# A change to a kernel

A Trainium2 kernel in Tile. Each change is traced through the code before it is run; then its result is given, and at the end why.

## The inputs

From the reference program:

~~~python
D_MODEL = 1024
BATCH = 1
SEQ = 512
DEPTH = 1
HEAD_DIM = 64
NSA_HEADS = 8
NSA_KV = 2
SWA_HEADS = 8
SWA_KV = 1
CMP_STRIDE = 16
CMP_LEN = 2 * CMP_STRIDE
CMP_HIDDEN = 256
SEL_LEN = 64
SEL_TOPN = 16
SEL_LOCAL = 2
NSA_WINDOW = 512
SWA_WINDOW = 128
Q_BLOCK = 128
D_FF = 2816
ROPE_THETA = 10000.0
RMS_EPS = 1e-6
FFN_HALF = 0.5
NEG_INF = -1e30
FORCE = 1e9
NSA_Q_W = NSA_HEADS * HEAD_DIM
NSA_KV_W = NSA_KV * HEAD_DIM
NSA_GATE_W = 3 * NSA_HEADS
SWA_Q_W = SWA_HEADS * HEAD_DIM
SWA_KV_W = SWA_KV * HEAD_DIM
IN_WIDTHS = (NSA_Q_W, NSA_KV_W, NSA_KV_W, NSA_KV_W, NSA_KV_W, NSA_KV_W, NSA_KV_W, NSA_GATE_W,
             SWA_Q_W, SWA_KV_W, SWA_KV_W, D_MODEL, D_MODEL)
kernel_name = 'hybrid_nsa_swa_sink_macaron'
_drawn_inputs = setup_inputs
def setup_inputs(seed: int = 0) -> dict:
    key = jax.random.key(seed)
    ks = jax.random.split(key, 24)
    f32 = jnp.float32
    def w(k, shape, fan_in):
        return jax.random.normal(k, shape, f32) * fan_in ** -0.5
    def gain(k, shape):
        return 1.0 + 0.02 * jax.random.normal(k, shape, f32)
    w_in_width = sum(IN_WIDTHS)
    return {
        'x': jax.random.normal(ks[0], (BATCH, SEQ, D_MODEL), f32),
        'positions': jnp.broadcast_to(jnp.arange(SEQ, dtype=jnp.int32), (BATCH, SEQ)),
        'norm_ffn1': gain(ks[1], (DEPTH, D_MODEL)),
        'ffn1_gate': w(ks[2], (DEPTH, D_MODEL, D_FF), D_MODEL),
        'ffn1_up': w(ks[3], (DEPTH, D_MODEL, D_FF), D_MODEL),
        'ffn1_down': w(ks[4], (DEPTH, D_FF, D_MODEL), D_FF),
        'norm_mix': gain(ks[5], (DEPTH, D_MODEL)),
        'w_in': w(ks[6], (DEPTH, D_MODEL, w_in_width), D_MODEL),
        'cmp_pe_k': 0.1 * jax.random.normal(ks[7], (DEPTH, CMP_LEN, HEAD_DIM), f32),
        'cmp_k_w1': w(ks[8], (DEPTH, CMP_LEN * HEAD_DIM, CMP_HIDDEN), CMP_LEN * HEAD_DIM),
        'cmp_k_w2': w(ks[9], (DEPTH, CMP_HIDDEN, HEAD_DIM), CMP_HIDDEN),
        'cmp_pe_v': 0.1 * jax.random.normal(ks[10], (DEPTH, CMP_LEN, HEAD_DIM), f32),
        'cmp_v_w1': w(ks[11], (DEPTH, CMP_LEN * HEAD_DIM, CMP_HIDDEN), CMP_LEN * HEAD_DIM),
        'cmp_v_w2': w(ks[12], (DEPTH, CMP_HIDDEN, HEAD_DIM), CMP_HIDDEN),
        'swa_sinks': jax.random.normal(ks[13], (DEPTH, SWA_HEADS), f32),
        'w_branch_a': w(ks[14], (DEPTH, NSA_Q_W, D_MODEL), NSA_Q_W),
        'w_branch_b': w(ks[15], (DEPTH, SWA_Q_W, D_MODEL), SWA_Q_W),
        'w_out': w(ks[16], (DEPTH, D_MODEL, D_MODEL), D_MODEL),
        'norm_ffn2': gain(ks[17], (DEPTH, D_MODEL)),
        'ffn2_gate': w(ks[18], (DEPTH, D_MODEL, D_FF), D_MODEL),
        'ffn2_up': w(ks[19], (DEPTH, D_MODEL, D_FF), D_MODEL),
        'ffn2_down': w(ks[20], (DEPTH, D_FF, D_MODEL), D_FF),
        'norm_final': gain(ks[21], (D_MODEL,)),
    }
def setup_inputs(seed=0):
    import zlib
    import numpy as np
    out = dict(_drawn_inputs(seed))
    spreads = {}
    factors = {'norm_ffn1': 6.123,
     'norm_mix': 8.0,
     'cmp_pe_k': 8.0,
     'cmp_pe_v': 21.508,
     'swa_sinks': 64.0,
     'norm_ffn2': 7.318,
     'norm_final': 7.504}
    for name, (base, spread) in spreads.items():
        noise = np.random.default_rng([zlib.crc32(name.encode()), seed]).standard_normal(out[name].shape)
        drawn = base * np.exp(spread * noise) if base else spread * noise
        out[name] = jnp.asarray(drawn.astype(out[name].dtype))
    for name, factor in factors.items():
        out[name] = (out[name] * factor).astype(out[name].dtype)
    return out
~~~

## The kernel

This version passes the check below. Parts that the changes do not touch are left out, as marked.

~~~python
import math
from contextlib import ExitStack
from itertools import chain
import concourse.bass as bass
import concourse.tile as tile
from concourse import mybir
from concourse._compat import with_exitstack
F32 = mybir.dt.float32
F32R = mybir.dt.float32r
I32 = mybir.dt.int32
AF = mybir.ActivationFunctionType
OP = mybir.AluOpType
AX = mybir.AxisListType
S = 512
D = 1024
KD = D // 128
DFF = 2816
NF = DFF // 128
EPS = 1e-6
THIRDS = ((0, 8), (8, 16), (16, 22))
# ... lines 21 to 26 stand in the diff
TWO_PI = 2 * math.pi
MAGIC = 1.5 * 2.0 ** 23
def parts(x):
    out = []
    for _ in range(3):
# ... lines 32 to 39 left out
def f32(ap):
    return ap.bitcast(F32)
class Weights:
    SLOTS = 4
    AHEAD = 2
    RAW = 4
    def __init__(self, tc, ctx):
        self.nc = tc.nc
        self.raw_pool = ctx.enter_context(tc.tile_pool(name="wraw", bufs=self.RAW))
        pool = ctx.enter_context(tc.tile_pool(name="wring", bufs=1))
        self.hi = pool.tile([128, self.SLOTS, 8, 128], F32R, name="whi")
        self.lo = pool.tile([128, self.SLOTS, 8, 128], F32R, name="wlo")
        self.blocks = []
# ... lines 53 to 58 stand in the diff
        while len(self.raw) <= n and len(self.raw) < len(self.blocks):
            ap, nk, ncol = self.blocks[len(self.raw)]
            t = self.raw_pool.tile([128, 8, 128], F32, name="raw")
            self.nc.sync.dma_start(t[:, :nk, :ncol], ap)
            self.raw.append(t)
    def prep(self, n):
        nc = self.nc
        while self.prepped <= n and self.prepped < len(self.blocks):
            i = self.prepped
            self.load(i + self.RAW - 1)
            _, nk, ncol = self.blocks[i]
            src = self.raw[i][:, :nk, :ncol]
# ... lines 71 to 77 stand in the diff
        self.prep(i + self.AHEAD)
        self.pos += 1
        s = i % self.SLOTS
        return self.hi[:, s], self.lo[:, s]
    def next_pair(self):
        i = self.pos
        assert i % 2 == 0
        self.prep(i + 1 + self.AHEAD)
        self.pos += 2
        s = i % self.SLOTS
        return self.hi[:, s:s + 2], self.lo[:, s:s + 2]
def flat(t):
    return t.rearrange("p a b -> p (a b)")
def dram(ap, offset, pattern):
    return bass.AP(tensor=ap.tensor, offset=ap.offset + offset, ap=pattern)
def cols(w, width, r0, nk, c0, n):
    return dram(w, r0 * width + c0, [[width, 128], [128 * width, nk], [1, n]])
# ... lines 95 to 98 left out
    def add(self, *gens):
        self.queue.extend(gens)
# ... lines 101 to 110 left out
    def until(self, n):
        while len(self.queue) > n:
            for _ in self.queue.pop(0):
                pass
@with_exitstack
def layer(ctx, tc, a, out, dbg=None):
    nc = tc.nc
    tensor, scalar, vector, gpsimd = nc.tensor, nc.scalar, nc.vector, nc.gpsimd
    const = ctx.enter_context(tc.tile_pool(name="const", bufs=1))
    main = ctx.enter_context(tc.tile_pool(name="main", bufs=1))
    psum = ctx.enter_context(tc.tile_pool(name="psum", bufs=2, space=bass.MemoryType.PSUM))
    W = Weights(tc, ctx)
# ... lines 123 to 132 stand in the diff
        tensor.matmul(out, lhsT, rhs, start=start, stop=stop)
# ... lines 134 to 142 stand in the diff
                W.plan(cols(a[f"ffn{n}_down"], D, f0 * 128, f1 - f0, d * 128, 128), f1 - f0)
    def plan_in(c0, n):
# ... lines 145 to 151 stand in the diff
    for n in ("cmp_k_w1", "cmp_v_w1"):
# ... lines 153 to 160 stand in the diff
        W.plan(cols(a["w_branch_a"], D, 0, 4, d * 128, 128), 4)
    for d in range(KD):
        plan_in(C_GA + d * 128, 128)
        plan_in(C_GB + d * 128, 128)
# ... lines 165 to 169 left out
    uh = main.tile([128, KD, S], F32R, name="uh")
    ul = main.tile([128, KD, S], F32R, name="ul")
    G = main.tile([128, 16, S], F32R, name="G")
# ... lines 173 to 178 stand in the diff
    vector.memset(mhalf, -0.5)
    gpsimd.affine_select(ident, ones, pattern=[[-1, 128]], compare_op=OP.is_equal, fill=0.0, base=0,
                         channel_multiplier=1)
# ... lines 182 to 187 left out
    tkc = const.tile([128, 4, 64], F32, name="tkc")
    tks = const.tile([128, 4, 64], F32, name="tks")
# ... lines 190 to 192 left out
    sink = const.tile([128, 2, 8], F32, name="sink")
    mask_n = const.tile([128, 512], F32, name="mask_n")
    mask_s = const.tile([128, 256], F32, name="mask_s")
    mask_c = const.tile([128, 4, 32], F32, name="mask_c")
    seen = const.tile([128, 1], F32, name="seen")
    fold = const.tile([128, 192], F32, name="fold")
    s2, fold_e, fold_o = fold[:, 64:128], fold[:, 64:192], fold[:, 0:128]
    def build_masks():
# ... lines 201 to 208 left out
        gpsimd.memset(mask_c, 0.0)
        gpsimd.affine_select(mask_c, mask_c, pattern=[[128, 4], [-16, 32]], compare_op=OP.is_ge, fill=BIG,
                             base=-31, channel_multiplier=1)
# ... lines 212 to 219 stand in the diff
        pc = p.tile([128, 1], I32, name="pc")
        vector.memset(pc, 0)
# ... lines 222 to 229 left out
        vector.tensor_tensor(ang, p5[:, :, None].to_broadcast([128, 5, 32]),
                             inv[:, None, :].to_broadcast([128, 5, 32]), op=OP.mult)
        def times_rounded(dst, src, by):
            vector.tensor_scalar(dst, src, by, MAGIC, op0=OP.mult, op1=OP.add)
# ... lines 234 to 252 stand in the diff
        vector.tensor_scalar(m, ang, -1.0, None, op0=OP.mult)
        vector.tensor_tensor(m, m, ang, op=OP.max)
        vector.tensor_scalar(m, m, -1.0, HALF_PI, op0=OP.mult, op1=OP.add)
        for c in (0, 32):
            scalar.activation(cos[:, :, c:c + 32], m, AF.Sin)
    def norm_in(d, norm):
        g = gains[:, norm, d:d + 1]
        scalar.activation(uh[:, d], h[:, d], AF.Identity, scale=g)
        vector.scalar_tensor_tensor(ul[:, d], h[:, d], g, f32(uh[:, d]), op0=OP.mult, op1=OP.subtract)
        square(d)
    def square(d):
# ... lines 264 to 270 stand in the diff
        ps = tbank()
        for t in range(4):
            mm(ps[:, 0, t:t + 1], sqacc[:, t * 128:(t + 1) * 128], ones[:, :1], True, True)
# ... lines 274 to 277 left out
        b = temp.tile([128, 4], F32, name="nb", bufs=1)
        vector.tensor_tensor(b, y, y, op=OP.mult)
        vector.tensor_tensor(b, b, v, op=OP.mult)
        vector.tensor_scalar(b, b, -0.5, 1.5, op0=OP.mult, op1=OP.add)
        col = temp.tile([128, 4], F32, name="rcol", bufs=1)
# ... lines 283 to 289 stand in the diff
        for t in range(4):
            mm(ps[:, t], ones, dg[:, t], True, True)
        scalar.copy(r_b, flat(ps))
    def mm3(ps, w, x, n):
        (wh, wl), (xh, xl) = w, x
        for k in range(n):
            mm(ps, wh[:, k], xh(k), k == 0, False)
            mm(ps, wh[:, k], xl(k), False, False)
# ... lines 298 to 323 stand in the diff
                vector.scalar_tensor_tensor(h[:, d], po, 0.5, h[:, d], op0=OP.mult, op1=OP.add)
                if third == 2:
                    after(d)
    with pool("temp1", 2) as temp, pool("start") as start:
# ... lines 328 to 330 left out
        for i, n in enumerate(("norm_ffn1", "norm_mix", "norm_ffn2", "norm_final")):
            nc.scalar.dma_start(rows[8 * i:8 * i + 8], dram(a[n], 0, [[128, 8], [1, 128]]))
# ... lines 333 to 358 stand in the diff
    with ExitStack() as mixing:
        temp = mixing.enter_context(pool("temp2"))
        qk = mixing.enter_context(pool("qk"))
        kv_stack = mixing.enter_context(ExitStack())
        kvp = kv_stack.enter_context(pool("kv"))
        ks_t = qk.tile([128, 2, S], F32R, name="ks_t")
        vs = qk.tile([128, 4, 128], F32R, name="vs")
        kc_t = qk.tile([128, 2, 64], F32R, name="kc_t")
        vc = qk.tile([32, 2, 128], F32R, name="vc")
        gate = qk.tile([128, 4, 24], F32, name="gate")
        nrow = qk.tile([128, 4], F32, name="nrow")
# ... lines 370 to 393 stand in the diff
                    for x in ("turn_a", "turn_b"))
            c = tc_[:, t0:t0 + nt, None, :].to_broadcast([128, nt, nh, 64])
            vector.tensor_tensor(o, src, c, op=OP.mult)
            for x, y in ((0, 32), (32, 0)):
                sn = ts_[:, t0:t0 + nt, None, x:x + 32].to_broadcast([128, nt, nh, 32])
                vector.tensor_tensor(b[..., x:x + 32], src[..., y:y + 32], sn, op=OP.mult)
            gpsimd.tensor_tensor(o, o, b, op=OP.add)
            return o
        def split_v(dst, src, t):
            scalar.activation(dst[..., 0:64], src, AF.Identity, scale=col[:, t:t + 1])
            vector.scalar_tensor_tensor(dst[..., 64:128], src, col[:, t:t + 1], f32(dst[..., 0:64]),
                                        op0=OP.mult, op1=OP.subtract)
        def twice(dst_h, dst_l, src, n):
            b = src[:, :, None, :].to_broadcast([src.shape[0], n, 2, 64])
            dh = dst_h.rearrange("p n (two d) -> p n two d", two=2)
            dl = dst_l.rearrange("p n (two d) -> p n two d", two=2)
            scalar.copy(dh, b)
            vector.tensor_tensor(dl, b, f32(dh), op=OP.subtract)
        def heads(ps, n=64):
            return ps.rearrange("p t (a d) -> p t a d", d=n)
        later = []
        def kv_done(ty, kd):
            def done(t0, ps):
                p = heads(ps)
                kk = rope(p[:, :, 0:2], t0, 2, 2, tkc, tks)
                for t in range(2):
                    twice(kd[:, t0 + t, :, 0], kd[:, t0 + t, :, 1], kk[:, t], 2)
                    split_v(v[:, ty, t0 + t], p[:, t, 2:4], t0 + t)
                if t0 == 2:
                    later.append(k_turn(ty, kd))
            return done
# ... lines 425 to 434 stand in the diff
                qq = rope(heads(ps), t0, 2, 4, tqc, tqs)
                ql = temp.tile([128, 2, 4, 128], F32R, name="ql")
                split(ql[..., 0:64], ql[..., 64:128], qq)
                later.append(q_turn(slot0 + t0, ql))
# ... lines 439 to 468 stand in the diff
                    pass
        def with_later(g):
            todo, later[:] = list(later), []
            for n, us in enumerate(g):
                yield us
                if n >= 2:
                    while todo:
                        try:
                            yield next(todo[0])
                            break
                        except StopIteration:
                            todo.pop(0)
            for x in todo:
                yield from x
        def compress_in(ix, kcv, blk):
            full = cmp_p.tile([128, 16, 64], F32, name="blk_f")
            vector.memset(full[:, :, 31:64:32], 0.0)
            for g in range(2):
                ps = tbank()
# ... lines 488 to 534 left out
                    kb = cmp_p.tile([64, 64], F32, name="kb")
# ... lines 536 to 553 left out
        with pool("cmp", side="right") as cmp_p:
            kcv = cmp_p.tile([128, 4, 4, 128], F32, name="kcv")
            kd0 = G[:, 4:8].rearrange("p t (g n c) -> p t g n c", g=2, n=2)
            blk = [G[:, i:i + 4].rearrange("p n (j c) -> p (n j) c", c=128) for i in (8, 12)]
            def kcv_done(t0, ps):
                for t in range(2):
                    p = heads(ps)[:, t]
                    scalar.activation(kcv[:, t0 + t].rearrange("p a (two d) -> p a two d", two=2),
                                      p[:, :, None, :].to_broadcast([128, 4, 2, 64]), AF.Identity,
# ... lines 563 to 569 stand in the diff
            next(g)
            norm_rows(col)
            vector.tensor_scalar(nrow, col, -1.0, None, op0=OP.mult)
            rb = col[:, :, None].to_broadcast([128, 4, 64])
            for t_k, t_q, base in ((tkc, tqc, cos), (tks, tqs, sin)):
# ... lines 575 to 661 stand in the diff
            for i in range(4):
# ... lines 663 to 689 stand in the diff
                u.least = lambda hd, h0=u.h0: sink[:, 1, h0 + hd:h0 + hd + 1]
# ... lines 691 to 763 stand in the diff
            def ml(k):
                return pts[:, k] if k < 4 else more[:, k - 4]
            for d in range(KD):
# ... lines 767 to 781 left out
            for d in range(KD):
                ps = acc(False)
                mm3(ps, W.next(), m_in, KD)
                vector.tensor_tensor(h[:, d], ps, h[:, d], op=OP.add)
# ... lines 786 to 800 stand in the diff
                scalar.activation(o_t[:, t], o_t[:, t], AF.Identity, scale=col[:, t:t + 1])
            else:
                vector.tensor_scalar(o_t[:, t], o_t[:, t], col[:, t:t + 1], None, op0=OP.mult)
# ... lines 804 to 824 left out
~~~

## The check

Each version is built for the chip and then run in the instruction-level simulator with its race detector on. The run must end, and the outputs must be finite and agree with the reference within bounds. A version can fail by a data race, a semaphore race, a deadlock, NaN or inf, wrong values, a read of memory that it has not written, or a refusal by the build. The simulator fills memory that was never written with NaN and refuses most reads of bytes that still belong to an earlier tile. Tile gives a tile its slot at its first write; tiles of one tag take their slots in the order in which the code first writes them, while other ready work may be reordered; a deadlock over slots is found when the kernel is built.

## Change 1, to the kernel above

~~~diff
--- before.py
+++ after.py
@@ -21,6 +21,7 @@
 WIN = 3992
 C_Q, C_KC, C_SLC, C_WIN, C_GATE, C_SQ, C_SK, C_GA, C_GB = 0, 512, 768, 1024, 1280, 1304, 1816, 1944, 2968
 BIG = 1e30
+FILL = 0.6
 TOP = 3e38
 PI = 3.1415925
 HALF_PI = math.pi / 2
@@ -53,6 +54,7 @@
         self.raw = []
         self.prepped = 0
         self.pos = 0
+        self.low = tc.nc.vector
     def plan(self, ap, nk, nc=128):
         self.blocks.append((ap, nk, nc))
     def load(self, n):
@@ -71,7 +73,7 @@
             hi = self.hi[:, i % self.SLOTS, :nk, :ncol]
             lo = self.lo[:, i % self.SLOTS, :nk, :ncol]
             nc.scalar.copy(hi, src)
-            nc.vector.tensor_tensor(lo, src, f32(hi), op=OP.subtract)
+            self.low.tensor_tensor(lo, src, f32(hi), op=OP.subtract)
             self.prepped += 1
     def next(self):
         i = self.pos
@@ -123,10 +125,10 @@
     ctx.enter_context(tc.manual_schedule())
     turn = [0]
     def acc(filler=True):
-        turn[0] ^= 1
-        return psum.tile([128, 512], F32, name="acc" if filler or turn[0] else "o")
-    def tbank():
-        return psum.tile([128, 4, 128], F32, name="tp")
+        turn[0] += 1
+        return psum.tile([128, 512], F32, name="acc" if filler else ("acc", "o", "s")[turn[0] % 3])
+    def tbank(dtype=F32):
+        return psum.tile([128, 4, 128], dtype, name="tp")
     def pool(name, bufs=1, side="left"):
         return tc.tile_pool(name=name, bufs=bufs, side=side, reuse_waits="tile")
     def mm(out, lhsT, rhs, start, stop):
@@ -134,9 +136,9 @@
     def split(hi, lo, src):
         scalar.copy(hi, src)
         vector.tensor_tensor(lo, src, f32(hi), op=OP.subtract)
-    def plan_ffn(n):
+    def plan_ffn(n, begun=0):
         for f0, f1 in THIRDS:
-            for f in range(f0, f1):
+            for f in range(max(f0, begun), f1):
                 for w in ("gate", "up"):
                     W.plan(cols(a[f"ffn{n}_{w}"], DFF, 0, KD, f * 128, 128), KD)
             for d in range(KD):
@@ -145,7 +147,7 @@
         for c in range(c0, c0 + n, 128):
             m = min(128, c0 + n - c)
             W.plan(cols(a["w_in"], WIN, 0, KD, c, m), KD, m)
-    plan_ffn(1)
+    plan_ffn(1, 2)
     plan_in(C_KC, 256)
     plan_in(C_SLC, 256)
     plan_in(C_WIN, 256)
@@ -153,8 +155,8 @@
         for r in range(2):
             for c in range(2):
                 W.plan(cols(a[n], 256, r * 1024, 8, c * 128, 128), 8)
-    plan_in(C_GATE, 24)
     plan_in(C_SK, 128)
+    plan_in(C_GATE, 128)
     plan_in(C_Q, 512)
     plan_in(C_SQ, 512)
     for d in range(KD):
@@ -173,6 +175,7 @@
     sqacc = main.tile([128, S], F32, name="sqacc")
     r_b = main.tile([128, S], F32, name="r_b")
     ident = const.tile([128, 128], F32, name="ident")
+    ident_r = const.tile([128, 128], F32R, name="ident_r")
     ones = const.tile([128, 128], F32, name="ones")
     mhalf = const.tile([128, 4], F32, name="mhalf")
     vector.memset(ones, 1.0)
@@ -212,8 +215,6 @@
         gpsimd.affine_select(seen, ones[:, :1], pattern=[[0, 1]], compare_op=OP.is_ge, fill=0.0, base=-31,
                              channel_multiplier=1)
         gpsimd.memset(fold, 0.0)
-        vector.tensor_copy(fold[0:64, 64:128], ident[0:64, 0:64])
-        vector.tensor_copy(fold[64:128, 64:128], ident[64:128, 64:128])
     def rope_tables(p):
         inv = p.tile([128, 32], F32, name="inv")
         nc.scalar.dma_start(inv, dram(a["inv_freq"], 0, [[0, 128], [1, 32]]))
@@ -234,19 +235,24 @@
             vector.tensor_scalar(dst, dst, MAGIC, None, op0=OP.subtract)
         def less(dst, f, part, src):
             vector.scalar_tensor_tensor(dst, f, -part, src, op0=OP.mult, op1=OP.add)
+        yield
         times_rounded(n, ang, 1.0 / 65536)
         less(ang, n, 65536.0, ang)
         times_rounded(k, ang, 1.0 / TWO_PI)
         times_rounded(q, n, WRAP / TWO_PI)
+        yield
         for part in TWO_PI_PARTS:
             less(ang, k, part, ang)
+        yield
         for part, c in zip(TWO_PI_PARTS, WRAP_PARTS):
             vector.tensor_scalar(m, n, c, None, op0=OP.mult)
             less(m, q, part, m)
             vector.tensor_tensor(ang, ang, m, op=OP.add)
+            yield
         times_rounded(w, ang, 1.0 / TWO_PI)
         for part in TWO_PI_PARTS:
             less(ang, w, part, ang)
+        yield
         vector.tensor_scalar(ang, ang, PI, -PI, op0=OP.min, op1=OP.max)
         scalar.activation(sin[:, :, 0:32], ang, AF.Sin, scale=-1.0)
         scalar.activation(sin[:, :, 32:64], ang, AF.Sin)
@@ -264,7 +270,7 @@
         if d == 0:
             gpsimd.tensor_tensor(sqacc, h[:, d], h[:, d], op=OP.mult)
         else:
-            sq = temp.tile([128, S], F32, name="sq", bufs=1)
+            sq = temp.tile([128, S], F32, name="turn_a", bufs=1)
             gpsimd.tensor_tensor(sq, h[:, d], h[:, d], op=OP.mult)
             gpsimd.tensor_tensor(sqacc, sqacc, sq, op=OP.add)
     def norm_col():
@@ -283,7 +289,7 @@
         vector.tensor_tensor(col, y, b, op=OP.mult)
         return col
     def norm_rows(col):
-        dg = temp.tile([128, S], F32, name="sq", bufs=1).rearrange("p (t c) -> p t c", t=4)
+        dg = sqacc.rearrange("p (t c) -> p t c", t=4)
         for t in range(4):
             vector.tensor_scalar(dg[:, t], ident, col[:, t:t + 1], None, op0=OP.mult)
         ps = tbank()
@@ -298,26 +304,32 @@
             mm(ps, wl[:, k], xh(k), False, k == n - 1)
     u_in = (lambda k: uh[:, k]), (lambda k: ul[:, k])
     g_in = (lambda k: G[:, k]), (lambda k: G[:, 8 + k])
-    def ffn(after):
+    def swiglu(pg, pu, j):
+        z = temp.tile([128, S], F32, name="z")
+        vector.tensor_tensor(z, pg, r_b, op=OP.mult)
+        s = temp.tile([128, S], F32, name="s")
+        scalar.activation(s, z, AF.Silu)
+        t = temp.tile([128, S], F32, name="t")
+        vector.tensor_tensor(t, pu, r_b, op=OP.mult)
+        g = temp.tile([128, S], F32, name="g")
+        vector.tensor_tensor(g, s, t, op=OP.mult)
+        split(G[:, j], G[:, 8 + j], g)
+    def ffn(after, begun=(), side=None):
         for third, (f0, f1) in enumerate(THIRDS):
-            for f in range(f0, f1):
+            for f in range(f0 + (len(begun) if f0 == 0 else 0), f1):
                 pg = acc(False)
                 mm3(pg, W.next(), u_in, KD)
-                if f == 0:
+                if f == len(begun):
                     col = norm_col()
                 pu = acc(False)
                 mm3(pu, W.next(), u_in, KD)
-                if f == 0:
+                if f == len(begun):
                     norm_rows(col)
-                z = temp.tile([128, S], F32, name="z")
-                vector.tensor_tensor(z, pg, r_b, op=OP.mult)
-                s = temp.tile([128, S], F32, name="s")
-                scalar.activation(s, z, AF.Silu)
-                t = temp.tile([128, S], F32, name="t")
-                vector.tensor_tensor(t, pu, r_b, op=OP.mult)
-                g = temp.tile([128, S], F32, name="g")
-                vector.tensor_tensor(g, s, t, op=OP.mult)
-                split(G[:, f - f0], G[:, 8 + f - f0], g)
+                    for j, b in enumerate(begun):
+                        swiglu(*b, j)
+                swiglu(pg, pu, f - f0)
+                if side is not None:
+                    next(side, None)
             for d in range(KD):
                 po = acc(False)
                 mm3(po, W.next(), g_in, f1 - f0)
@@ -333,26 +345,60 @@
         for i, n in enumerate(("cmp_pe_k", "cmp_pe_v")):
             nc.scalar.dma_start(rows[32 + 16 * i:48 + 16 * i], dram(a[n], 0, [[128, 16], [1, 128]]))
         nc.scalar.dma_start(posi[64:68], dram(a["positions"], 0, [[128, 4], [1, 128]]))
+        w_in0 = start.tile([128, KD, 2, 256], F32, name="w_in0")
         for c in range(4):
             nc.sync.dma_start(x[:, :, c * 256:(c + 1) * 256],
                               dram(a["x"], c * 256, [[D, 128], [128 * D, 4], [1, 256]]))
+            for i, n in enumerate(("ffn1_gate", "ffn1_up")):
+                nc.sync.dma_start(w_in0[:, 2 * c:2 * c + 2, i], cols(a[n], DFF, c * 256, 2, 0, 256))
         for i, n in enumerate(("cmp_k_w2", "cmp_v_w2")):
             nc.scalar.dma_start(w2[:, i], dram(a[n], 0, [[64, 128], [128 * 64, 2], [1, 64]]))
         nc.scalar.dma_start(sink[:, 0], dram(a["swa_sinks"], 0, [[0, 128], [1, 8]]))
         vector.tensor_copy(rows[64:68], posi[64:68])
+        vector.tensor_copy(ident_r, ident)
         ps = tbank()
         tensor.transpose(ps[:, 0, :68], rows[:68], ident[:68, :68])
         vector.tensor_copy(cols_c, ps[:, 0, :68])
-        vector.tensor_scalar(sink[:, 1], sink[:, 0], -1.0, None, op0=OP.mult)
-        for d in range(KD):
+        begun = [[acc(False) for _ in range(2)] for _ in range(2)]
+        def x_in(d):
             ps = tbank()
             for t in range(4):
                 tensor.transpose(ps[:, t], x[:, t, d * 128:(d + 1) * 128], ident)
             vector.tensor_copy(h[:, d], flat(ps))
             norm_in(d, 0)
-        build_masks()
-        rope_tables(start)
-        ffn(lambda d: norm_in(d, 1))
+            src = w_in0[:, d].rearrange("p m (f c) -> p f m c", f=2)
+            hi, lo = (w[:, :, d].rearrange("p (f m) c -> p f m c", f=2) for w in (W.hi, W.lo))
+            scalar.copy(hi, src)
+            vector.tensor_tensor(lo, src, f32(hi), op=OP.subtract)
+        def begin(f, m, k):
+            s = 2 * f + m
+            mm(begun[f][m], W.hi[:, s, k], uh[:, k], k == 0, False)
+            mm(begun[f][m], W.hi[:, s, k], ul[:, k], False, False)
+            mm(begun[f][m], W.lo[:, s, k], uh[:, k], False, k == KD - 1)
+        x_in(0)
+        for d in range(KD):
+            if d + 1 < KD:
+                x_in(d + 1)
+            if d < KD - 2:
+                for f in range(2):
+                    for m in range(2):
+                        begin(f, m, d)
+        W.load(2)
+        for f in range(2):
+            for m in range(2):
+                for d in (KD - 2, KD - 1):
+                    begin(f, m, d)
+        def side_work():
+            for _ in range(2):
+                yield
+            build_masks()
+            yield
+            vector.tensor_scalar(sink[:, 1], sink[:, 0], -1.0, None, op0=OP.mult)
+            vector.tensor_copy(fold[0:64, 64:128], ident[0:64, 0:64])
+            vector.tensor_copy(fold[64:128, 64:128], ident[64:128, 64:128])
+            yield
+            yield from rope_tables(start)
+        ffn(lambda d: norm_in(d, 1), begun, side_work())
     if dbg == 1:
         nc.sync.dma_start(out, h)
         return
@@ -370,24 +416,19 @@
         k_t = kvp.tile([128, 2, 2, 2, S], F32R, name="k_t")
         v = kvp.tile([128, 2, 4, 2, 128], F32R, name="v")
         col = None
-        def project(n, done):
-            pair = n == 256
-            hi, lo = W.next_pair() if pair else W.next()
-            for t0 in range(0, 4, 2 if pair else 4):
-                ps = acc()
-                view = ps.rearrange("p (t c) -> p t c", c=256 if pair else 128)
-                for t in range(t0, t0 + (2 if pair else 4)):
-                    o = view[:, t - t0, :n]
-                    ts = slice(t * 128, t * 128 + 128)
+        def project(done):
+            hi, lo = W.next_pair()
+            for t0 in (0, 2):
+                ps = acc().rearrange("p (t c) -> p t c", t=2)
+                for t in range(2):
+                    ts = slice((t0 + t) * 128, (t0 + t) * 128 + 128)
                     for k in range(KD):
-                        wh = hi[:, :, k] if pair else hi[:, k, :n]
-                        wl = lo[:, :, k] if pair else lo[:, k, :n]
-                        mm(o, uh[:, k, ts], wh, k == 0, False)
-                        mm(o, uh[:, k, ts], wl, False, False)
-                        mm(o, ul[:, k, ts], wh, False, k == KD - 1)
+                        mm(ps[:, t], uh[:, k, ts], hi[:, :, k], k == 0, False)
+                        mm(ps[:, t], uh[:, k, ts], lo[:, :, k], False, False)
+                        mm(ps[:, t], ul[:, k, ts], hi[:, :, k], False, k == KD - 1)
                         if k % 2:
-                            yield 6 * max(n, 64) / 2400
-                done(t0, view)
+                            yield 0.65
+                done(t0, ps)
         def rope(src, t0, nt, nh, tc_, ts_):
             n = nt * nh * 64
             o, b = (temp.tile([128, S], F32, name=x)[:, :n].rearrange("p (t a d) -> p t a d", t=nt, a=nh)
@@ -425,10 +466,10 @@
         def k_turn(ty, kd):
             for g in range(2):
                 for part in range(2):
-                    ps = tbank()
+                    ps = tbank(F32R)
                     for t in range(4):
-                        tensor.transpose(ps[:, t], f32(kd[:, t, g, part]), ident)
-                    (scalar.copy if part else vector.tensor_copy)(k_t[:, ty, g, part], flat(ps))
+                        tensor.transpose(ps[:, t], kd[:, t, g, part], ident_r)
+                    (scalar.copy if part else vector.tensor_copy)(k_t[:, ty, g, part], f32(flat(ps)))
                     yield 0.25
         def q_done(slot0):
             def done(t0, ps):
@@ -439,30 +480,30 @@
             return done
         def q_turn(slot, ql):
             for t in range(2):
-                ps = tbank()
+                ps = tbank(F32R)
                 for hd in range(4):
-                    tensor.transpose(ps[:, hd], f32(ql[:, t, hd]), ident)
-                scalar.copy(G[:, slot + t], flat(ps))
+                    tensor.transpose(ps[:, hd], ql[:, t, hd], ident_r)
+                scalar.copy(G[:, slot + t], f32(flat(ps)))
                 yield 0.25
-        def skv_done(t0, ps):
-            kk = rope(ps[:, :, None, 0:64], 0, 4, 1, tkc, tks)
-            kd = G[:, 2:4].rearrange("p n (t c) -> p n t c", t=4)
-            twice(kd[:, 0], kd[:, 1], kk[:, :, 0], 4)
-            for t in range(4):
-                split_v(vs[:, t:t + 1], ps[:, t:t + 1, 64:128], t)
-            def turn():
-                for part in range(2):
-                    p = tbank()
-                    for t in range(4):
-                        tensor.transpose(p[:, t], f32(kd[:, part, t]), ident)
-                    (scalar.copy if part else vector.tensor_copy)(ks_t[:, part], flat(p))
-                    yield 0.25
-            later.append(turn())
-        def gate_done(t0, ps):
-            for t in range(4):
-                scalar.activation(gate[:, t], ps[:, t, 0:24], AF.Exp, scale=nrow[:, t:t + 1])
-            vector.tensor_scalar(gate, gate, 1.0, None, op0=OP.add)
-            vector.reciprocal(gate, gate)
+        sk_dup = G[:, 2:4].rearrange("p n (t c) -> p n t c", t=4)
+        def skv_gate_done(t0, ps):
+            ts = slice(t0, t0 + 2)
+            kk = rope(ps[:, :, None, 0:64], t0, 2, 1, tkc, tks)
+            twice(sk_dup[:, 0, ts], sk_dup[:, 1, ts], kk[:, :, 0], 2)
+            for t in range(2):
+                split_v(vs[:, t0 + t:t0 + t + 1], ps[:, t:t + 1, 64:128], t0 + t)
+                scalar.activation(gate[:, t0 + t], ps[:, t, 128:152], AF.Exp, scale=nrow[:, t0 + t:t0 + t + 1])
+            if t0 == 2:
+                vector.tensor_scalar(gate, gate, 1.0, None, op0=OP.add)
+                vector.reciprocal(gate, gate)
+                later.append(sk_turn())
+        def sk_turn():
+            for part in range(2):
+                p = tbank(F32R)
+                for t in range(4):
+                    tensor.transpose(p[:, t], sk_dup[:, part, t], ident_r)
+                (scalar.copy if part else vector.tensor_copy)(ks_t[:, part], f32(flat(p)))
+                yield 0.25
         def run(*gens):
             for g in gens:
                 for _ in g:
@@ -563,7 +604,7 @@
                                       scale=col[:, t0 + t:t0 + t + 1])
                 if t0 == 2:
                     later.extend((compress_in(0, kcv, blk[0]), compress_in(1, kcv, blk[1])))
-            g = project(256, kcv_done)
+            g = project(kcv_done)
             for _ in range(3):
                 next(g)
             col = norm_col()
@@ -575,87 +616,25 @@
                 vector.tensor_tensor(t_k, base[:, :4], rb, op=OP.mult)
                 vector.tensor_scalar(t_q, t_k, -0.125, None, op0=OP.mult)
             run(g)
-            run(with_later(project(256, kv_done(0, kd0))))
-            run(with_later(project(256, kv_done(1, kd0))))
+            run(with_later(project(kv_done(0, kd0))))
+            run(with_later(project(kv_done(1, kd0))))
             run(with_later(compress(0, blk[0])))
             run(with_later(compress(1, blk[1])))
-            run(with_later(project(24, gate_done)))
-            run(with_later(project(128, skv_done)))
-            run(with_later(project(256, q_done(0))))
+            run(with_later(project(skv_gate_done)))
+            run(with_later(project(q_done(0))))
             run(*later)
             later.clear()
-        fill = Filler()
         def filler(g):
             yield from g
             while later:
                 yield from later.pop(0)
-        fill.add(filler(project(256, q_done(4))), filler(project(256, q_done(8))))
         att_stack = mixing.enter_context(ExitStack())
         att = att_stack.enter_context(pool("att", side="right"))
+        pt_bufs = [(G[:, 12], G[:, 13]), (G[:, 14], G[:, 15])]
         pt_turn = [0]
-        pt_bufs = [[(G[:, 12], G[:, 13]), (G[:, 14], G[:, 15])]]
         class Unit:
-            pass
-        def unit_scores(u, hd):
-            q = G[:, u.slot, hd * 128:hd * 128 + 128]
-            ps = psum.tile([128, 512], F32, name="s")
-            for part in range(2):
-                mm(ps[:, :u.n], q, u.k(part), part == 0, part == 1)
-            vector.tensor_tensor_reduce(ps[:, :u.n], ps[:, :u.n], u.mask, 1.0, u.least(hd), OP.add, OP.min,
-                                        u.m[:, hd:hd + 1])
-            scalar.activation(u.p[:, hd, :u.n], ps[:, :u.n], AF.Exp, bias=u.m[:, hd:hd + 1], scale=-1.0,
-                              accum_out=u.sum[:, hd:hd + 1])
-        def cmp_scores(u):
-            ps = psum.tile([128, 512], F32, name="s")
-            view = ps[:, :128].rearrange("p (a c) -> p a c", a=4)
-            for hd in range(4):
-                for part in range(2):
-                    mm(view[:, hd], G[:, u.slot, hd * 128:hd * 128 + 128], u.k(part), part == 0, part == 1)
-            sm = att.tile([128, 4, 32], F32, name="sm")
-            vector.tensor_tensor(sm, view, mask_c[:, u.i, None, :].to_broadcast([128, 4, 32]), op=OP.add)
-            vector.tensor_reduce(u.m, sm, AX.X, OP.min)
-            for hd in range(4):
-                scalar.activation(u.p[:, hd], sm[:, hd], AF.Exp, bias=u.m[:, hd:hd + 1], scale=-1.0,
-                                  accum_out=u.sum[:, hd:hd + 1])
-        def unit_weights(u):
-            c = att.tile([128, 4], F32, name="c", bufs=2)
-            if u.ty == "s":
-                e = att.tile([128, 4], F32, name="e")
-                vector.tensor_tensor(e, u.m, sink[:, 0, u.h0:u.h0 + 4], op=OP.add)
-                scalar.activation(e, e, AF.Exp)
-                vector.tensor_tensor(u.sum, u.sum, e, op=OP.add)
-            vector.reciprocal(c, u.sum)
-            if u.ty != "s":
-                vector.tensor_tensor(c, c, u.gate, op=OP.mult)
-            if u.ty == 2:
-                if u.i == 0:
-                    vector.tensor_scalar(c, c, seen, None, op0=OP.mult)
-                vector.tensor_tensor(u.p, u.p, c[:, :, None].to_broadcast([128, 4, 32]), op=OP.mult)
-            else:
-                for hd in range(4):
-                    gpsimd.tensor_scalar(u.p[:, hd, :u.n], u.p[:, hd, :u.n], c[:, hd:hd + 1], 1.0, op0=OP.mult,
-                                         op1=OP.mult)
-        def unit_turn(u, kb):
-            n = 32 if u.ty == 2 else 128
-            ps = tbank()
-            for hd in range(4):
-                tensor.transpose(ps[:n, hd], u.p[:, hd, kb * n:kb * n + n], ident)
-            pt_turn[0] ^= 1
-            ph, pl = pt_bufs[0][pt_turn[0]]
-            split(ph[:n], pl[:n], flat(ps)[:n])
-            return ph[:n], pl[:n]
-        def unit_values(u, kb, p):
-            first, last = kb == 0 and u.first, kb == u.nb - 1 and u.last
-            mm(u.o.ps, u.v(kb), p[0], first, False)
-            mm(u.o.ps, u.v(kb), p[1], False, last)
-        def output(u):
-            xs = att.tile([128, 2, 2, 128], F32, name="xs")
-            scalar.copy(xs.rearrange("p a b c -> p (a b c)"), u.o.ps)
-            ps = tbank()
-            mm(ps[:, 0:2], fold_e, xs[:, :, 0], True, False)
-            mm(ps[:, 0:2], fold_o, xs[:, :, 1], False, True)
-            o = flat(ps)[:, 0:256]
-            split(G[:, u.slot, 0:256], G[:, u.slot, 256:512], o)
+            begun = scored = ready = False
+            turned = 0
         class Out:
             ps = None
         def nsa_units(g):
@@ -663,27 +642,27 @@
                 o = Out()
                 for ty in (0, 1, 2):
                     u = Unit()
-                    u.ty, u.i, u.slot, u.o = ty, i, 4 * g + i, o
+                    u.ty, u.i, u.slot, u.o, u.after = ty, i, 4 * g + i, o, None
                     u.first, u.last = ty == 0, ty == 2
+                    branch = (1, 2, 0)[ty]
+                    u.gate = gate[:, i, branch * 8 + g * 4:branch * 8 + g * 4 + 4]
                     if ty == 2:
                         u.n, u.nb = 32, 1
-                        u.k = lambda part: kc_t[:, part, g * 32:g * 32 + 32]
-                        u.v = lambda kb: vc[:, g]
+                        u.k = lambda part, g=g: kc_t[:, part, g * 32:g * 32 + 32]
+                        u.v = lambda kb, g=g: vc[:, g]
                     else:
                         u.n, u.nb = 128 * (i + 1), i + 1
                         u.mask = mask_n[:, 384 - 128 * i:]
                         u.least = lambda hd: TOP
-                        u.k = lambda part, ty=ty, n=u.n: k_t[:, ty, g, part, :n]
-                        u.v = lambda kb, ty=ty: v[:, ty, kb, g]
-                    branch = (1, 2, 0)[ty]
-                    u.gate = gate[:, i, branch * 8 + g * 4:branch * 8 + g * 4 + 4]
+                        u.k = lambda part, ty=ty, g=g, n=u.n: k_t[:, ty, g, part, :n]
+                        u.v = lambda kb, ty=ty, g=g: v[:, ty, kb, g]
                     yield u
         def swa_units(half):
             for i in range(4):
                 u = Unit()
-                u.ty, u.i, u.slot, u.o, u.h0 = "s", i, 8 + 4 * half + i, Out(), 4 * half
+                k0 = max(i - 1, 0)
+                u.ty, u.i, u.slot, u.o, u.h0, u.after = 3, i, 8 + 4 * half + i, Out(), 4 * half, None
                 u.first = u.last = True
-                k0 = max(i - 1, 0)
                 u.nb = i + 1 - k0
                 u.n = 128 * u.nb
                 u.mask = mask_s[:, 256 - u.n:]
@@ -691,73 +670,159 @@
                 u.k = lambda part, k0=k0, n=u.n: ks_t[:, part, k0 * 128:k0 * 128 + n]
                 u.v = lambda kb, k0=k0: vs[:, k0 + kb]
                 yield u
+        def scores(u, hs):
+            ps = psum.tile([128, 512], F32, name="s")
+            view = ps.rearrange("p (a c) -> p a c", c=u.n) if u.n in (128, 256) else ps[:, None, :u.n]
+            if u.ty == 2:
+                view = ps[:, :128].rearrange("p (a c) -> p a c", c=32)
+            for j, hd in enumerate(hs):
+                for part in range(2):
+                    mm(view[:, j], G[:, u.slot, hd * 128:hd * 128 + 128], u.k(part), part == 0, part == 1)
+            return view
+        def score_least(u, hs, view):
+            if u.ty == 2:
+                sm = att.tile([128, 4, 32], F32, name="sm")
+                vector.tensor_tensor(sm, view, mask_c[:, u.i, None, :].to_broadcast([128, 4, 32]), op=OP.add)
+                vector.tensor_reduce(u.m, sm, AX.X, OP.min)
+                return sm
+            for j, hd in enumerate(hs):
+                vector.tensor_tensor_reduce(view[:, j], view[:, j], u.mask, 1.0, u.least(hd), OP.add, OP.min,
+                                            u.m[:, hd:hd + 1])
+            return view
+        def score_exp(u, hs, view):
+            for j, hd in enumerate(hs):
+                scalar.activation(u.p[:, hd, :u.n], view[:, j], AF.Exp, bias=u.m[:, hd:hd + 1], scale=-1.0,
+                                  accum_out=u.sum[:, hd:hd + 1])
+            if u.ty == 3:
+                h0 = slice(hs[0], hs[-1] + 1)
+                scalar.activation(u.e[:, h0], u.e[:, h0], AF.Exp)
+        def score_scale(u, hs):
+            h0 = slice(hs[0], hs[-1] + 1)
+            if u.ty == 3:
+                vector.tensor_tensor(u.sum[:, h0], u.sum[:, h0], u.e[:, h0], op=OP.add)
+            vector.reciprocal(u.c[:, h0], u.sum[:, h0])
+            if u.ty < 3:
+                vector.tensor_tensor(u.c[:, h0], u.c[:, h0], u.gate[:, h0], op=OP.mult)
+            if u.ty == 2:
+                if u.i == 0:
+                    vector.tensor_scalar(u.c, u.c, seen, None, op0=OP.mult)
+                vector.tensor_tensor(u.p, u.p, u.c[:, :, None].to_broadcast([128, 4, 32]), op=OP.mult)
+                return
+            for hd in hs:
+                gpsimd.tensor_scalar(u.p[:, hd, :u.n], u.p[:, hd, :u.n], u.c[:, hd:hd + 1], 1.0, op0=OP.mult,
+                                     op1=OP.mult)
+        def output(u):
+            up = att.tile([64, 2, 2, 128], F32, name="up")
+            o = att.tile([128, 2, 128], F32, name="osum")
+            x = u.o.ps.rearrange("p (a b c) -> p a b c", a=2, b=2)
+            scalar.copy(up.rearrange("p a b c -> p (a b c)"), u.o.ps[64:128])
+            for odd in range(2):
+                vector.tensor_tensor(o[odd * 64:odd * 64 + 64], x[0:64, :, odd], up[:, :, odd], op=OP.add)
+            split(G[:, u.slot, 0:256], G[:, u.slot, 256:512], flat(o))
+            if u.after is not None:
+                u.after()
         def attend(units, us):
-            cur = None
-            for nxt in chain(units, (None,)):
-                if nxt is not None:
-                    nxt.m = att.tile([128, 4], F32, name="m4", bufs=2)
-                    nxt.sum = att.tile([128, 4], F32, name="sum4", bufs=2)
-                    if nxt.ty == 2:
-                        nxt.p = att.tile([128, 4, 32], F32, name="pc")
-                    else:
-                        nxt.p = att.tile([128, 4, S], F32, name="p", bufs=2)
-                if cur is not None and cur.first:
-                    cur.o.ps = psum.tile([128, 512], F32, name="o")
-                steps = max(0 if nxt is None else 1 if nxt.ty == 2 else 4, 0 if cur is None else cur.nb)
-                turned = None
-                for st in range(steps + 1):
-                    if nxt is not None:
-                        if nxt.ty == 2:
-                            if st == 0:
-                                cmp_scores(nxt)
-                        elif st < 4:
-                            unit_scores(nxt, st)
-                    done = turned
-                    turned = None
-                    if cur is not None and st < cur.nb:
-                        turned = unit_turn(cur, st)
-                    if done is not None:
-                        unit_values(cur, st - 1, done)
-                    fill(us)
-                if nxt is not None:
-                    unit_weights(nxt)
-                if cur is not None and cur.last:
-                    output(cur)
-                cur = nxt
-        def nsa_all():
-            yield from nsa_units(0)
-            fill.until(1)
-            yield from nsa_units(1)
-        attend(nsa_all(), 0.5)
-        fill.until(0)
-        kv_stack.close()
-        abp = mixing.enter_context(pool("branch"))
-        am = abp.tile([128, KD, S], F32, name="am")
-        pts = abp.tile([128, 4, S], F32R, name="pts")
-        pt_bufs[0] = [(pts[:, 0], pts[:, 1]), (pts[:, 2], pts[:, 3])]
+            units = list(units)
+            s_ops = []
+            for n, u in enumerate(units):
+                per = 4 if u.n <= 128 else 2 if u.n <= 256 else 1
+                s_ops += [(n, list(range(x, x + per))) for x in range(0, 4, per)]
+            t_ops = [(n, kb) for n, u in enumerate(units) for kb in range(u.nb)]
+            exps, lows, values = [], [], []
+            while s_ops or t_ops or exps or lows or values:
+                now_values, values = values, []
+                for u, kb, p in now_values:
+                    if kb == 0 and u.first:
+                        u.o.ps = psum.tile([128, 512], F32, name="o")
+                    mm(u.o.ps, u.v(kb), p[0], kb == 0 and u.first, False)
+                    mm(u.o.ps, u.v(kb), p[1], False, kb == u.nb - 1 and u.last)
+                turn = None
+                if t_ops and units[t_ops[0][0]].ready:
+                    n, kb = t_ops.pop(0)
+                    u = units[n]
+                    w = 32 if u.ty == 2 else 128
+                    ps = tbank()
+                    for hd in range(4):
+                        tensor.transpose(ps[:w, hd], u.p[:, hd, kb * w:kb * w + w], ident)
+                    turn = u, kb, flat(ps)[:w], w
+                score = None
+                if s_ops and (s_ops[0][0] < 2 or not t_ops or s_ops[0][0] <= t_ops[0][0] + 1):
+                    n, hs = s_ops.pop(0)
+                    u = units[n]
+                    if hs[0] == 0:
+                        if u.before is not None:
+                            u.before()
+                        u.m, u.sum, u.c, u.e = (att.tile([128, 4], F32, name=x, bufs=2) for x in ("m", "sum", "c", "e"))
+                        u.p = (att.tile([128, 4, 32], F32, name="pc") if u.ty == 2 else
+                               att.tile([128, 4, S], F32, name="p", bufs=2))
+                    score = u, hs, scores(u, hs)
+                fill(us)
+                now_exps, exps = exps, []
+                for x in now_exps:
+                    score_exp(*x)
+                now_lows, lows = lows, []
+                if turn is not None:
+                    u, kb, ps, w = turn
+                    pt_turn[0] ^= 1
+                    ph, pl = (b[:w] for b in pt_bufs[pt_turn[0]])
+                    scalar.copy(ph, ps)
+                    lows.append((u, kb, ps, ph, pl))
+                for u, kb, ps, ph, pl in now_lows:
+                    vector.tensor_tensor(pl, ps, f32(ph), op=OP.subtract)
+                    values.append((u, kb, (ph, pl)))
+                if score is not None:
+                    u, hs, view = score
+                    view = score_least(u, hs, view)
+                    if u.ty == 3:
+                        h0 = slice(hs[0], hs[-1] + 1)
+                        vector.tensor_tensor(u.e[:, h0], u.m[:, h0],
+                                             sink[:, 0, u.h0 + hs[0]:u.h0 + hs[-1] + 1], op=OP.add)
+                    exps.append((u, hs, view))
+                for u, hs, _ in now_exps:
+                    score_scale(u, hs)
+                    u.ready = u.ready or hs[-1] == 3
+                for u, kb, _ in now_values:
+                    if kb == u.nb - 1 and u.last:
+                        output(u)
+        W.low = gpsimd
+        fill = Filler()
+        fill.add(filler(project(q_done(4))), filler(project(q_done(8))))
+        branch_pool = []
+        def nsa_done():
+            kv_stack.close()
+            abp = mixing.enter_context(pool("branch"))
+            am = abp.tile([128, KD, S], F32, name="am")
+            pts = abp.tile([128, 4, S], F32R, name="pts")
+            pt_bufs[:] = [(pts[:, 0], pts[:, 1]), (pts[:, 2], pts[:, 3])]
+            branch_pool.extend((am, pts))
+            fill.add(filler(project(q_done(12))), branch_a(am))
         def view(slot0, part):
             return lambda k: G[:, slot0 + 4 * (k // 2):slot0 + 4 * (k // 2) + 4,
                                part * 256 + k % 2 * 128:part * 256 + k % 2 * 128 + 128]
         a_in, b_in = (view(0, 0), view(0, 1)), (view(8, 0), view(8, 1))
-        def branch_a():
+        def branch_a(am):
             for d in range(KD):
-                w = W.next()
                 ps = acc()
                 o = ps.rearrange("p (t c) -> p t c", t=4)
-                (wh, wl), (xh, xl) = w, a_in
+                (wh, wl), (xh, xl) = W.next(), a_in
                 for k in range(4):
                     mm(o, wh[:, k], xh(k), k == 0, False)
                     mm(o, wh[:, k], xl(k), False, False)
                     mm(o, wl[:, k], xh(k), False, k == 3)
-                    yield 0.64
+                    yield 0.65
                 scalar.copy(am[:, d], ps)
-        def swa_all():
-            yield from swa_units(0)
-            fill.until(1)
-            yield from swa_units(1)
-        fill.add(filler(project(256, q_done(12))), branch_a())
-        attend(swa_all(), 0.5)
+        units = [[*nsa_units(0)], [*nsa_units(1)], [*swa_units(0)], [*swa_units(1)]]
+        for g in units:
+            for u in g:
+                u.before = None
+        units[1][0].before = lambda: fill.until(1)
+        units[2][0].before = lambda: fill.until(0)
+        units[3][0].before = lambda: fill.until(1)
+        units[1][-1].after = nsa_done
+        attend([u for g in units for u in g], FILL)
         fill.until(0)
+        W.low = vector
+        am, pts = branch_pool
         att_stack.close()
         with pool("merge", 2, side="right") as mp:
             more = mp.tile([128, 4, S], F32R, name="more", bufs=1)
@@ -786,15 +851,22 @@
                 norm_in(d, 2)
     with pool("temp3", 2) as temp, pool("end") as end:
         o_t = end.tile([128, 4, D], F32, name="o_t")
+        scaled = []
+        def turn_out():
+            d, hg = scaled.pop(0)
+            ps = tbank()
+            for t in range(4):
+                tensor.transpose(ps[:, t], hg[:, t * 128:(t + 1) * 128], ident)
+            scalar.copy(o_t[:, :, d * 128:(d + 1) * 128], ps)
         def last(d):
             square(d)
             hg = temp.tile([128, S], F32, name="hg")
             scalar.activation(hg, h[:, d], AF.Identity, scale=gains[:, 3, d:d + 1])
-            ps = tbank()
-            for t in range(4):
-                tensor.transpose(ps[:, t], hg[:, t * 128:(t + 1) * 128], ident)
-            scalar.copy(o_t[:, :, d * 128:(d + 1) * 128], ps)
+            scaled.append((d, hg))
+            if d:
+                turn_out()
         ffn(last)
+        turn_out()
         col = norm_col()
         for t in range(4):
             if t % 2:
~~~

### Trace

1. Hunks in order.
 - `FILL`, and `self.low`, which picks the engine for the weight low part.
 - `acc(False)` cycles the tags acc, o, s; `tbank` takes a dtype.
 - `plan_ffn(1, 2)` drops the first four weight blocks; SK and a 128-wide GATE become a pair.
 - `ident_r` is added; the `fold` copies move; `rope_tables` becomes a generator.
 - `square` uses tag `turn_a`; `norm_rows` builds its diagonals in `sqacc`.
 - `swiglu` is split out, and `ffn` gains `begun` and `side`.
 - `w_in0` (16 KiB a partition) with `x_in` and `begin` starts four accumulations early.
 - `project` becomes pair-only; SK and gate merge; transposes become F32R.
 - `attend` becomes a software pipeline; `output` folds halves without matmuls; `nsa_done` swaps pools mid-attention.
 - The final transposes are delayed by one.

2. PSUM tags. Four tags (acc, o, s, tp) times `bufs=2` of 2 KiB give 8 banks. `begun` takes turns 1 to 4: o, s, acc, o. At f=2, `pg` is turn 5 (s, second slot) and `pu` turn 6 (acc, second slot). Does f=3 stall? Turn 7 is o, whose first tile is read by `swiglu(*b, j)`, emitted at f=2 before `mm3` of f=3. The slot comes free.

3. Early weights. `W.hi[:, :, d]` seen as (f m) makes slot 2f+m, and `begin` reads `s = 2 * f + m`. `w_in0[:, 2c:2c+2, i]` receives rows c*256 on, columns 0 to 255, so index d holds rows 128d+p and (f c) splits F blocks 0 and 1. The main loop begins d=0..5, always after `x_in(d + 1)`; the second loop takes 6 and 7. Each group opens with `k == 0` and closes with wl at k=7, each in its own bank. Ring blocks 0 to 2 overwrite slots 0 to 2 only at the first `W.next()`, later in the code; Tile orders writes after reads. The plan starts at f=2, as does the loop.

4. Norm. Is `sqacc` overwritten before its column sums are read? `norm_col` issues its matmuls from `sqacc` before `norm_rows(col)` writes `dg`; the next `square(0)` comes in the last third, after the `ones, dg` matmuls. Tile tracks both hazards. `begun` results meet `r_b` only after `norm_rows`, and `swiglu` writes G 0, 1, then f-f0=2.

5. Side work. `next(side, None)` runs 20 times (f=2..21). Thirteen calls finish it, inside the `start` scope. Masks, negated sinks and `fold` are first needed in mixing.

6. Space. Weights 48 KiB; `main` about 84; visible consts about 8; `temp1` about 18; `start` now 32 plus small tables. That is near 200 KiB of 208. Several const lines are left out, so the total cannot be closed. In mixing, branch (16+8) replaces kv (16+8).

7. Pair parity. ffn1 is 40+24=64 blocks, then 6, then 8 for compression: position 78, even. SK is 78, GATE 79, then four Q pairs. `hi[:, s:s + 2]` starts at 0 or 2. Columns 1280 to 1407 lie within WIN=3992; the done routine reads 128:152 only. `sk_turn` runs inside `with_later(project(q_done(0)))`; the Q turns writing G 2 and 3 run afterwards in `run(*later)`.

8. F32R transposes. `kd`, `ql` and `sk_dup` are views of F32R tiles written by `split` or `twice`; `ident_r` is written by `vector.tensor_copy`; output is F32R, the input's dtype. The Trainium skill's PSUM page says transposes write the input dtype uncast, and the words are then read by `f32(...)`. The values are already rounded, so the recopy keeps them. `W.low = gpsimd` touches raw, hi and lo, all in SBUF: legal for that engine.

9. `attend`, first trips. Unit 0 (n=128) has one s_op of four heads; scores and minima in trip 0, exp and scaling in trip 1, where `u.ready` turns true; transposes in trip 2, low part in trip 3, values in trip 4. Heads share a bank, but each two-part group ends before the next start flag clears bits, so finished sums keep their data. Unit n+2 scores only when `s_ops[0][0] <= t_ops[0][0] + 1`, so unit n's transposes are already emitted and the two `p` slots suffice. `pc` recurs every third unit. `e` is written only for ty 3; an unwritten tile takes no slot.

10. Can the tp tag deadlock? Turn k stays live until `vector.tensor_tensor(pl, ps, ...)` in trip k+1, after turn k+1 and after `fill(us)`. A `q_turn` in that fill wants a third tp tile and waits for the low subtract of k. That subtract needs only turn k's transposes and its `scalar.copy(ph, ps)`, emitted in trip k. Vector work ahead of it is `rope` and `split` from `q_done`, whose matmuls precede `q_turn` on the tensor queue, because `filler` drains `project` first. `fill.until` keeps the same order. So no cycle.

11. Buffers pt. Trip k writes A, k+1 writes B; trip k+2 emits A's value matmuls before its own turn writes A. After `nsa_done`, a SWA turn may still use G 12 to 15, but `q_done(12)` writes there later, with the reads already emitted. `kv_stack.close()` follows the last read of `k_t` and `v`: unit 23 is ty 2, using `kc_t` and `vc`. `units[3][0].before` needs unit 27 at the front of t_ops, so the queue already holds q12 and branch_a.

12. `output`. Rows 64:128 are copied to `up` at partition 0; vector adds PSUM rows 0:64 with `up`, one PSUM input, a single SBUF input, into start 0 or 64. Columns (a b c) with b=odd land at partition odd*64+d, the same places that `fold_e` and `fold_o` filled. All three NSA units of a slot have been scored before G at that slot is overwritten.

13. Tail. `hg` has two slots: d is written, then d-1 transposed; the last `turn_out()` handles d=7 before the final scaling of `o_t`.

14. No fault follows from the printed lines. The riskiest new access is the third tp tile in a fill, closed by the low subtract depending only on work emitted before it; start-pool space and unseen builder rules on F32R remain as doubt. The forecast is a pass.

Verdict before the run: it passes the check (chance of passing: 77 in 100).

### Result

The version deadlocked.

~~~text
DeadlockException: Deadlock detected!
Tile raw_4058 (needed by I-4059, InstDMACopy from kernel.py::64) is waiting for a slot of tag 'raw' (without tag= or offset=, a tile's tag is its name) of pool 'wraw' (bufs=4); all of that tag's slots are held by raw_3354, raw_3528, raw_3532, raw_4054.
Tile tp_4008 (needed by I-4009, InstMatmult from kernel.py::485) is waiting for a slot of tag 'tp' (without tag= or offset=, a tile's tag is its name) of pool 'psum' (bufs=2); all of that tag's slots are held by tp_3956, tp_4002.
Tile ql_3999 (needed by I-4000, InstTensorCopy from kernel.py::137) is waiting for a slot of tag 'ql' (without tag= or offset=, a tile's tag is its name) of pool 'temp2' (bufs=1); all of that tag's slots are held by ql_3793.
If the tiles on a line above must be live at the same time, raise bufs= for their tag or give some of them another tag.
  line 893, in kernel: with tile.TileContext(nc) as tc:
~~~

## Trying a fix

`ql_3999` is the second `ql` of a `project`. Its first write, I-4000 (`scalar.copy` in `split`), waits for `ql_3793`, which the `q_turn` transposes still read. `tp_4002` is that turn's first bank: its copy queues behind I-4000. The second bank, `tp_4008` (I-4009, line 485), finds `tp_3956` held too: likely an attention turn whose copy and low subtract the change moved after `fill(us)`. So I-4009 waits for ScalarE, and I-4000 for I-4009; `raw_4058` follows. A repair must turn the first `ql` before the second is written, and emit older reads of `tp` before any filler, `before()` included: otherwise a drain puts `rope` ahead of the pending subtract. `bufs=2` for `ql` would cost 4 KiB, where the total is uncertain.

~~~diff
--- before.py
+++ after.py
@@ -626,5 +626,8 @@
             later.clear()
         def filler(g):
-            yield from g
+            for us in g:
+                yield us
+                while later:
+                    yield from later.pop(0)
             while later:
                 yield from later.pop(0)
@@ -746,4 +749,14 @@
                         tensor.transpose(ps[:w, hd], u.p[:, hd, kb * w:kb * w + w], ident)
                     turn = u, kb, flat(ps)[:w], w
+                now_lows, lows = lows, []
+                if turn is not None:
+                    u, kb, ps, w = turn
+                    pt_turn[0] ^= 1
+                    ph, pl = (b[:w] for b in pt_bufs[pt_turn[0]])
+                    scalar.copy(ph, ps)
+                    lows.append((u, kb, ps, ph, pl))
+                for u, kb, ps, ph, pl in now_lows:
+                    vector.tensor_tensor(pl, ps, f32(ph), op=OP.subtract)
+                    values.append((u, kb, (ph, pl)))
                 score = None
                 if s_ops and (s_ops[0][0] < 2 or not t_ops or s_ops[0][0] <= t_ops[0][0] + 1):
@@ -761,14 +774,4 @@
                 for x in now_exps:
                     score_exp(*x)
-                now_lows, lows = lows, []
-                if turn is not None:
-                    u, kb, ps, w = turn
-                    pt_turn[0] ^= 1
-                    ph, pl = (b[:w] for b in pt_bufs[pt_turn[0]])
-                    scalar.copy(ph, ps)
-                    lows.append((u, kb, ps, ph, pl))
-                for u, kb, ps, ph, pl in now_lows:
-                    vector.tensor_tensor(pl, ps, f32(ph), op=OP.subtract)
-                    values.append((u, kb, (ph, pl)))
                 if score is not None:
                     u, hs, view = score
~~~

At every filler only the newest attention turn keeps a `tp` bank past it; the other bank cycles through tiles whose copies are emitted at once. Each `ql` is read out before the next split, so both slot waits point to earlier code, even inside `fill.until`. No space is added. Earlier turns write G 12 and 13 sooner within `q_done(12)`, but still after the old value matmuls. Unseen `Filler` lines and faults hidden behind the build error remain the doubt. Chance of passing: 82 in 100.

The patched version passed the check.

The run confirms the patched order for the check; it does not show which hunk sufficed, and the patched version was not run on a chip. The patch cures the cycle and gives up filler placed ahead of the turn's copy and pending subtract. "A repair must turn the first `ql`" is too strong: a second slot would also free I-4000. "Each `ql`" is false in `run(with_later(project(q_done(0))))`, which still relies on two free `tp` slots.

## Why change 1 failed

Under `tc.manual_schedule()` each engine issues its instructions in the order written, and a tile's slot comes free only after its last reader. A cycle can therefore join a slot wait to instructions that are independent as data. Before the change `filler` also left the first `ql` unread until the second half's `done`, but `unit_turn` emitted its whole `split` before `fill(us)`. Both `tp` slots could then serve one `q_turn`: its transposes of the first `ql` could all run, and free the blocked `split`, before any of its own copies queued behind that `split`.

On a chip. The build stops while the instructions are being ordered, so no program exists and nothing reaches a chip.

The trace in hindsight. Step 10 named the right tag and the right `fill(us)`, then closed the case wrongly with "So no cycle". The inputs of the low subtract are indeed queued before the fill of trip k+1, but the subtract itself follows that fill on the vector queue, behind whatever `split` the fill emits. The copy of the turn made in the fill's own trip also stands after `fill(us)`. The step never listed the neighbours on the scalar queue, and no step counted the slots of `ql`.

It also cited "`filler` drains `project` first" as protection. That order is what leaves two `ql` tiles open at once. Step 7 met the same order, with the Q turns run later in `run(*later)`, again without counting `ql`. No attention turn is open there, so both `tp` slots can serve one `q_turn`; the patched version keeps that order and passes.

The printed `q_done` calls `temp.tile([128, 2, 4, 128], F32R, name="ql")` for each `t0`, and `pool` defaults to `bufs=1`. Together with the lines after `fill(us)`, that was enough. Step 14's closing line falls with step 10.

To carry over. When a change moves a filler call between a tile's writer and its last reader, list what the filler can emit on the reader's engine, and count the slots of every tag those instructions wait for, including one-slot tags such as `ql` whose release is itself emitted later.
